# Reworking the tensor engine's warm-up matmuls at kernel start and at the layer boundary, with the start-up order of input loads and of the root diagonals

A Trainium2 kernel in raw Bass, reviewed for correctness before it was run.

## The reference

~~~python
import math
import jax, jax.numpy as jnp
from jax import lax
import numpy as np
D_MODEL = 1024
BATCH = 1
SEQ = 512
DEPTH = 2
DEC_BATCH = 8
DEC_SEQ = 8
PAST_LEN = 256
PAGE_SIZE = 128
D_MIX = D_MODEL
D_A = D_MIX // 2
H_A = 8
DH_A = D_A // H_A
CHUNK = 128
D_B = D_MIX - D_A
H_B = 4
DV = D_B // H_B
DK = DV // 2
D_QK = H_B * 2 * DK
D_IN = 2 * D_A + 2 * D_QK + D_B
Q_BLOCK = 128
ATTN_SCALE = DK ** -0.5
NEG_INF = -1e30
N_GROUPS = 4
E_PER = 4
N_EXP = N_GROUPS * E_PER
TOP_K = 2
D_E = 256
EPS = 1e-6
kernel_name = "hymba_chunkmlp_diffattn_hmoe_step"
def rmsnorm(x, g):
    xf = x.astype(jnp.float32)
    y = xf * lax.rsqrt(jnp.mean(xf * xf, axis=-1, keepdims=True) + EPS)
    return y.astype(x.dtype) * g
def in_proj(x, g1, w_in, av_g, qn_g, kn_g):
    b, t, _ = x.shape
    z = rmsnorm(x, g1) @ w_in
    a = jax.nn.gelu(z[..., :2 * D_A])
    u = a[..., :D_A]
    va = rmsnorm(a[..., D_A:], av_g)
    q = z[..., 2 * D_A:2 * D_A + D_QK].reshape(b, t, H_B, 2, DK)
    k = z[..., 2 * D_A + D_QK:2 * D_A + 2 * D_QK].reshape(b, t, H_B, 2, DK)
    vb = z[..., 2 * D_A + 2 * D_QK:].reshape(b, t, H_B, DV)
    return u, va, rmsnorm(q, qn_g), rmsnorm(k, kn_g), vb
def masked_ws(ws):
    tril = jnp.tril(jnp.ones((CHUNK, CHUNK), dtype=bool))
    return jnp.where(tril[None], ws, jnp.zeros_like(ws))
def chunk_mix_prompt(va, ws_m, bs):
    b, t, _ = va.shape
    vc = va.reshape(b, t // CHUNK, CHUNK, H_A, DH_A)
    s = jnp.einsum('hts,bcshd->bcthd', ws_m, vc) + bs.T[None, None, :, :, None]
    return s.reshape(b, t, D_A)
def chunk_mix_sample(va, ws_m, bs):
    b, n, _ = va.shape
    vs = va.reshape(b, n, H_A, DH_A)
    s = jnp.einsum('hts,bshd->bthd', ws_m[:, :n, :n], vs) + bs[:, :n].T[None, :, :, None]
    return s.reshape(b, n, D_A)
def diff_lambda(lq1, lk1, lq2, lk2, lam_init):
    f = jnp.float32
    return (jnp.exp(jnp.sum(lq1.astype(f) * lk1.astype(f))) -
            jnp.exp(jnp.sum(lq2.astype(f) * lk2.astype(f))) + lam_init)
def diff_core(q, k, v, mask, lam):
    s = jnp.einsum('bqhmd,bkhmd->bhmqk', q, k).astype(jnp.float32) * ATTN_SCALE
    s = jnp.where(mask[None, None, None], s, NEG_INF)
    p = jax.nn.softmax(s, axis=-1)
    a = p[:, :, 0] - lam * p[:, :, 1]
    return jnp.einsum('bhqk,bkhd->bqhd', a.astype(v.dtype), v)
def attn_prompt(q, k, v, lam):
    b, t = q.shape[:2]
    kpos = jnp.arange(t)
    def blk(i):
        qs = lax.dynamic_slice_in_dim(q, i * Q_BLOCK, Q_BLOCK, axis=1)
        qpos = i * Q_BLOCK + jnp.arange(Q_BLOCK)
        return diff_core(qs, k, v, kpos[None, :] <= qpos[:, None], lam)
    o = lax.map(blk, jnp.arange(t // Q_BLOCK))
    return jnp.moveaxis(o, 0, 1).reshape(b, t, H_B, DV)
def attn_sample(q, k_new, v_new, k_past, v_past, lam):
    n = q.shape[1]
    past = k_past.shape[1]
    k_all = jnp.concatenate([k_past, k_new], axis=1)
    v_all = jnp.concatenate([v_past, v_new], axis=1)
    mask = jnp.concatenate([jnp.ones((n, past), dtype=bool),
                            jnp.tril(jnp.ones((n, n), dtype=bool))], axis=1)
    return diff_core(q, k_all, v_all, mask, lam)
def merge_out(u, s_a, o_b, on_g, lam_init, w_out):
    b, t, _ = u.shape
    a_out = u * s_a
    b_out = (rmsnorm(o_b, on_g) * (1.0 - lam_init)).reshape(b, t, D_B)
    return jnp.concatenate([a_out, b_out], axis=-1) @ w_out
def hier_moe(x, g2, r_g, r_e, w_gate, w_up, w_down):
    b, t, d = x.shape
    h = rmsnorm(x, g2).reshape(b * t, d)
    pg = jax.nn.softmax((h @ r_g).astype(jnp.float32), axis=-1)
    gi = jnp.argmax(pg, axis=-1)
    gw = jnp.max(pg, axis=-1)
    le = (h @ r_e).astype(jnp.float32).reshape(-1, N_GROUPS, E_PER)
    le_sel = jnp.take_along_axis(le, gi[:, None, None], axis=1)[:, 0]
    tw, ti = lax.top_k(jax.nn.softmax(le_sel, axis=-1), TOP_K)
    tw = tw / jnp.sum(tw, axis=-1, keepdims=True)
    eidx = gi[:, None] * E_PER + ti
    gates = jnp.sum(jax.nn.one_hot(eidx, N_EXP, dtype=jnp.float32) * (gw[:, None] * tw)[..., None], axis=1)
    hg = jnp.einsum('nd,edf->nef', h, w_gate)
    hu = jnp.einsum('nd,edf->nef', h, w_up)
    a = jax.nn.silu(hg) * hu * gates.astype(h.dtype)[..., None]
    return jnp.einsum('nef,efd->nd', a, w_down).reshape(b, t, d)
def setup_inputs(seed: int = 0) -> dict:
    key = jax.random.key(seed)
    ks = jax.random.split(key, 26)
    n_pages = PAST_LEN // PAGE_SIZE
    n_used = DEC_BATCH * n_pages
    n_pool = n_used + n_used // 4
    f = jnp.float32
    nrm = lambda k, shape, s: jax.random.normal(k, shape, f) * s
    gain = lambda k, shape: 1.0 + 0.02 * jax.random.normal(k, shape, f)
    page_table = jax.random.permutation(ks[4], n_pool)[:n_used].reshape(DEC_BATCH, n_pages).astype(jnp.int32)
    return {
        "x_prompt": nrm(ks[0], (BATCH, SEQ, D_MODEL), 1.0),
        "x_sample": nrm(ks[1], (DEC_BATCH, DEC_SEQ, D_MODEL), 1.0),
        "cache_k": nrm(ks[2], (DEPTH, n_pool, PAGE_SIZE, H_B, 2 * DK), 1.0),
        "cache_v": nrm(ks[3], (DEPTH, n_pool, PAGE_SIZE, H_B, DV), 1.0),
        "page_table": page_table,
        "norm1_g": gain(ks[5], (DEPTH, D_MODEL)),
        "w_in": nrm(ks[6], (DEPTH, D_MODEL, D_IN), D_MODEL ** -0.5),
        "a_vnorm_g": gain(ks[7], (DEPTH, D_A)),
        "a_ws": nrm(ks[8], (DEPTH, H_A, CHUNK, CHUNK), CHUNK ** -0.5),
        "a_bs": 1.0 + nrm(ks[9], (DEPTH, H_A, CHUNK), 0.02),
        "qn_g": gain(ks[10], (DEPTH, DK)),
        "kn_g": gain(ks[11], (DEPTH, DK)),
        "lam_q1": nrm(ks[12], (DEPTH, DK), 0.1),
        "lam_k1": nrm(ks[13], (DEPTH, DK), 0.1),
        "lam_q2": nrm(ks[14], (DEPTH, DK), 0.1),
        "lam_k2": nrm(ks[15], (DEPTH, DK), 0.1),
        "b_onorm_g": gain(ks[16], (DEPTH, DV)),
        "w_out": nrm(ks[17], (DEPTH, D_MIX, D_MODEL), D_MIX ** -0.5),
        "norm2_g": gain(ks[18], (DEPTH, D_MODEL)),
        "router_g": nrm(ks[19], (DEPTH, D_MODEL, N_GROUPS), D_MODEL ** -0.5),
        "router_e": nrm(ks[20], (DEPTH, D_MODEL, N_EXP), D_MODEL ** -0.5),
        "w_gate": nrm(ks[21], (DEPTH, N_EXP, D_MODEL, D_E), D_MODEL ** -0.5),
        "w_up": nrm(ks[22], (DEPTH, N_EXP, D_MODEL, D_E), D_MODEL ** -0.5),
        "w_down": nrm(ks[23], (DEPTH, N_EXP, D_E, D_MODEL), D_E ** -0.5),
    }
def reference(x_prompt, x_sample, cache_k, cache_v, page_table, norm1_g, w_in, a_vnorm_g, a_ws, a_bs,
              qn_g, kn_g, lam_q1, lam_k1, lam_q2, lam_k2, b_onorm_g, w_out, norm2_g,
              router_g, router_e, w_gate, w_up, w_down):
    xp, xs = x_prompt, x_sample
    db, n_new = xs.shape[:2]
    past_len = page_table.shape[1] * cache_k.shape[2]
    kp_rows, vp_rows, ks_rows, vs_rows, cv_rows = [], [], [], [], []
    for l in range(DEPTH):
        lam_init = 0.8 - 0.6 * math.exp(-0.3 * l)
        lam = diff_lambda(lam_q1[l], lam_k1[l], lam_q2[l], lam_k2[l], lam_init)
        ws_m = masked_ws(a_ws[l])
        u, va, q, k, vb = in_proj(xp, norm1_g[l], w_in[l], a_vnorm_g[l], qn_g[l], kn_g[l])
        s_a = chunk_mix_prompt(va, ws_m, a_bs[l])
        o_b = attn_prompt(q, k, vb, lam)
        xp = xp + merge_out(u, s_a, o_b, b_onorm_g[l], lam_init, w_out[l])
        xp = xp + hier_moe(xp, norm2_g[l], router_g[l], router_e[l], w_gate[l], w_up[l], w_down[l])
        kp_rows.append(k.reshape(k.shape[0], k.shape[1], H_B, 2 * DK))
        vp_rows.append(vb)
        u, va, q, k, vb = in_proj(xs, norm1_g[l], w_in[l], a_vnorm_g[l], qn_g[l], kn_g[l])
        s_a = chunk_mix_sample(va, ws_m, a_bs[l])
        k_past = cache_k[l][page_table].reshape(db, past_len, H_B, 2, DK)
        v_past = cache_v[l][page_table].reshape(db, past_len, H_B, DV)
        o_b = attn_sample(q, k, vb, k_past, v_past, lam)
        xs = xs + merge_out(u, s_a, o_b, b_onorm_g[l], lam_init, w_out[l])
        xs = xs + hier_moe(xs, norm2_g[l], router_g[l], router_e[l], w_gate[l], w_up[l], w_down[l])
        ks_rows.append(k.reshape(db, n_new, H_B, 2 * DK))
        vs_rows.append(vb)
        cv_rows.append(va)
    k_prompt = jnp.stack(kp_rows)
    v_prompt = jnp.stack(vp_rows)
    k_sample = jnp.stack(ks_rows)
    v_sample = jnp.stack(vs_rows)
    chunk_v_sample = jnp.stack(cv_rows)
    return (xp, xs, k_prompt, v_prompt, k_sample, v_sample, chunk_v_sample)
_drawn_inputs = setup_inputs
def setup_inputs(seed=0):
    import zlib
    import numpy as np
    out = dict(_drawn_inputs(seed))
    spreads = {}
    factors = {'a_vnorm_g': 8.108, 'a_bs': 9.624, 'b_onorm_g': 2.966, 'norm2_g': 4.162}
    for name, (base, spread) in spreads.items():
        noise = np.random.default_rng([zlib.crc32(name.encode()), seed]).standard_normal(out[name].shape)
        drawn = base * np.exp(spread * noise) if base else spread * noise
        out[name] = __import__('jax').numpy.asarray(drawn.astype(out[name].dtype))
    for name, factor in factors.items():
        out[name] = (out[name] * factor).astype(out[name].dtype)
    return out
~~~

## The kernel before

This version passed the check below.

Parts that the change does not touch are left out, as marked.

~~~python
import math
from contextlib import ExitStack, contextmanager
import numpy as np
import concourse.bass as bass
from concourse import mybir
ALU = mybir.AluOpType
ACT = mybir.ActivationFunctionType
AX = mybir.AxisListType
F32 = mybir.dt.float32
BF16 = mybir.dt.bfloat16
P = 128
L = 2
D = 1024
KD = D // P
NT = 5
TP = 4
TOK = NT * P
SEQ = (0, 1, 2, TP, TP - 1)
LOW, HIGH = slice(0, P // 2), slice(P // 2, P)
NB, NS = 8, 8
NROW = NB * NS
H = 4
DK, DV = 64, 128
HA, DHA = 8, 64
PAGES = 2
NPOOL = 20
E, G, EG = 16, 4, 4
DE = 256
NR = G + E
EPS = 1e-6
SCALE = DK ** -0.5
W = 512
HALF = KD // 2
PIECE = HALF * W
RING = 6
N_IN = 10
N_OUT = 4
N_DENSE = N_IN + N_OUT
PER_EXPERT = 3
BUFFERS = RING + 4
W_LAYER = N_DENSE + E * PER_EXPERT
EXTRA = 12
PER_LAYER = W_LAYER + EXTRA * PER_EXPERT
SKIP = 65536.0
CREDIT = 8
_PAR = [("g2", KD), ("qn", 1), ("on", 1), ("keep", 1), ("init", 1), ("kn", DK), ("av", W),
        ("lam", 4 * DK), ("bs", 4 * P), ("router", KD * 20)]
PAR = {}
# ... lines 49 to 52 left out
NPAR = _at
C_ID, C_CAUSAL, C_BATCH, C_SPREAD, C_FIRST = (slice(i * P, (i + 1) * P) for i in range(5))
NC32 = 8 * P + 64 + NT * 4 + 32 + E * E + 3 * E
C_TRI = slice(5 * P, 7 * P)
C_IOTA = slice(7 * P, 8 * P + 64)
C_ROWS = slice(8 * P + 64, 8 * P + 64 + NT * 4)
C_SLOTS = slice(C_ROWS.stop, C_ROWS.stop + 32)
C_CLASS = slice(C_SLOTS.stop, C_SLOTS.stop + E * E)
C_TIE, C_BASE, C_CAP = (slice(C_CLASS.stop + i * E, C_CLASS.stop + (i + 1) * E) for i in range(3))
C_MAP0, C_MAP1 = slice(4 * P + 16, 4 * P + 17), slice(4 * P + 17, 4 * P + 18)
B_ID, B_CAUSAL = slice(0, P), slice(P, 2 * P)
B_SWAP, B_SWAP_CAUSAL = slice(2 * P, 3 * P), slice(3 * P, 4 * P)
PAIRS = NB // 2
STILL = 3
CLASSES = [[0], [1], [2], [e for e in range(STILL, E) if e % EG != EG - 1], [e for e in range(E) if e % EG == EG - 1]]
FIRST_PLACE = [0, 1, 2, STILL, E - G]
SLOTS = [[(0, 0, 128)], [(1, 0, 128)], [(2, 0, 128)], [(3, 0, 128)], [(7, 0, 96), (3, P, 32)], [(4, 0, 128)], [(9, 0, 64), (10, 0, 64)], [(5, 0, 128)],
         [(6, 0, 128)], [(11, 0, 64), (15, 0, 64)], [(8, 0, 96), (12, P, 32)], [(12, 0, 128)], [(13, 0, 128)], [(14, 0, 128)]]
NSLOT = len(SLOTS)
B_SAMPLE = slice(4 * P, 4 * P + PAIRS * P)
B_ONES, B_BEFORE, B_FOLD = (slice((4 + PAIRS + i) * P, (5 + PAIRS + i) * P) for i in range(3))
# ... lines 74 to 103 left out
TURNS = {"extra": EXTRA // 2 - 1}
# ... lines 105 to 151 left out
def program(nc, totals, d):
    Count.loops, Count.every, Count.layer = [], [], 0
    with ExitStack() as ctx:
        def sb(name, shape, dt=F32):
            return ctx.enter_context(nc.sbuf_tensor(name, shape, dt))
        def count(name, start=0, answers=None):
            return Count(ctx.enter_context(nc.semaphore(name)), name, totals, start, answers)
        h_rows = nc.dram_tensor("h_rows", [TOK, D], F32).ap()
        y_rows = nc.dram_tensor("y_rows", [2 * TOK, D], F32).ap()
# ... lines 161 to 210 left out
        M = sb("M", [P, NT * E], BF16)
# ... lines 212 to 223 left out
        ps = ctx.enter_context(nc.psum_tensor("ps", [P, 8, 512], F32))
# ... lines 225 to 234 left out
        FIRST = {"S0": 0, "J": 1, "T0": 2, "T1": 3, "S1": 4, "I": 5, "O": 6, "F": 7}
# ... lines 236 to 250 left out
        pool_passed = ctx.enter_context(nc.semaphore("pool_passed"))
# ... lines 252 to 260 left out
        passed = {e: ctx.enter_context(nc.semaphore(f"passed_{e}")) for e in ("sp", "act", "dve", "pe")}
        block = ctx.enter_context(nc.Block())
        GROUPS = [range(0, 1), range(1, 2), range(2, 3), range(3, 7), range(7, 11), range(11, NSLOT)]
        GROUPS += [range(E + 4 * i, E + 4 * i + 4) for i in range(EXTRA // 4)]
        EXTRA_AT = {"e": W_LAYER, "x": W_LAYER + 2 * PER_EXPERT}
        INDEX_AT = {1: 3, 3: 4, 5: 5, 7: 6, 9: 7, 11: 8}
        PLACES_AT = {1: 3, 3: 4, 5: 5, 6: 6, 8: 7, 10: 8}
        LAST = [n for n, parts in enumerate(SLOTS) if parts[0][0] >= E - G][0]
        LOW_AT = {LAST + 1: (0, 1), LAST + 2: (2, 3, 4)}
        def last_slot(b, below=NSLOT):
            return max(n for n in range(below) if n % 2 == b)
        def shares(n):
# ... lines 273 to 282 left out
        USES = []
# ... lines 284 to 288 left out
        LOADS = list(dict.fromkeys(part for part, _ in USES))
        assert len(LOADS) == E * PER_EXPERT
        PIECE_AT = {part: N_DENSE + j for j, part in enumerate(LOADS)}
        LAST_USE = {part: where for part, where in USES}
        PASSED = list(dict.fromkeys(where for _, where in USES))
        FREED = {where: [part for part in LOADS if LAST_USE[part] == where] for where in PASSED}
        GONE = [part for where in PASSED for part in FREED[where]]
        STEADY, EXTRA_BUFFERS = (6, 5, 7, 4, 8, 9, 2, 0, 3, 1), (2, 3, 6, 7, 8, 9)
        AHEAD = [4, 0, 5, 1, 2, 3]
        FIRST_OTHER = [j for j, c in enumerate(STEADY) if c >= RING][0]
# ... lines 299 to 301 left out
        SLOT = [*((i if i < N_IN else i + 2) % RING for i in range(N_DENSE)), *(holds[part] for part in LOADS), *(EXTRA_BUFFERS[j % RING] for j in range(EXTRA * PER_EXPERT))]
# ... lines 303 to 312 left out
        LARGE = {0: [("u", 2)], 1: [("u", 3)], 2: [("us", 0)], 4: [("va", 0)], 6: [("va", 1)], 8: [("va", 2)], 10: [("va", 3)],
                 12: [("y", (0, 0))], 14: [("y", (1, 0))]}
        EARLY = 1
        SMALL = {3: [("ss", 0)], 5: [("pT", 0)], 6: [("so", 0)], 7: [("ss", 1)], 9: [("pT", 1), ("mix", 0)], 10: [("so", 1)],
                 11: [("ss", 2)], 13: [("pT", 2), ("mix", 1)], 14: [("so", 2), ("mix", 2)], 15: [("ss", 3)],
                 16: [("mix", 3)], 17: [("pT", 3), ("wsS", 0)], 18: [("so", 3), ("mix", 4)]}
        FOLD_AT = {n - 1: g for n, works in SMALL.items() for name, g in works if name == "pT"}
        STEPS = TP * H + 3
        SAMPLE_IN = {"kv": "J", "qva": "S0"}
        SAMPLE_OUT = "J"
        HEADS_IN = ("T0", "T1", "O", "T0", "T1")
        def spare_turn(n):
            return f"T{(n + 1) % 2}"
        OT = {t: spare_turn(4 * t + 9) if t < TP - 1 else f"T{t % 2}" for t in range(NT)}
        SO_AT = {g: spare_turn(n) for n, works in SMALL.items() for name, g in works if name == "so"}
        PT_STEPS = [n for n, works in SMALL.items() for name, _ in works if name == "pT"]
        PT_AT = {g: spare_turn(n) for n, works in SMALL.items() for name, g in works if name == "pT"}
        def extra_slots(eng, name):
            eng.wait_ge(*dve_s.at("flags"))
            eng.sem_inc(passed[name], 1)
            return eng.value_load(flags[0:1, 0:1], min_val=0, max_val=EXTRA)
        @block.sync
        def _(sp):
            for c in [*read.values(), piece_used, kc_used, vc_used, x_ready, *hs_used]:
                sp.sem_inc(c.sem, c.begin)
            def x_load(t):
                n = NROW if t == TP else P
                sp.dma_start(x[0:n, t, :], d["xs"] if t == TP else d["xp"][t * P:(t + 1) * P, :]).then_inc(*x_in[t].inc(by=16))
            x_load(0)
            sp.dma_start(c32[:, C_ID], d["c32"][:, C_ID]).then_inc(*id_in.inc(by=16))
            sp.dma_start(g1_sb[:, :, :], d["g1"]).then_inc(*g1_in.inc(by=16))
            for l in layers():
                expert_at = {}
                for i in [*(AHEAD if l else range(RING)), *range(RING, W_LAYER)]:
                    if l * PER_LAYER + freed_before(i) + CREDIT > 0:
                        sp.wait_ge(piece_used.sem, l * PER_LAYER + (freed_before(i) + CREDIT))
                    if i == 1 and l == 0:
                        x_load(1)
                    if i == 2 and l == 0:
                        for t in range(2, NT):
                            x_load(t)
                        sp.dma_start(c32[:, P:NC32], d["c32"][:, P:NC32]).then_inc(*c32_in.inc(by=16))
                        sp.dma_start(cat_cols[:, 0:NC16], d["c16"]).then_inc(*c16_in.inc(by=16))
                    elif i == 2:
                        Count.layer = l - 1
                        sp.wait_ge(*high_in[TP].at("high"))
                        Count.layer = l
                    if i == N_DENSE:
                        sp.wait_ge(*full["O"].at("o", TP - 1))
                        sp.wait_ge(*full[SO_AT[3]].at("so", 3))
                    if i == N_DENSE + FIRST_OTHER:
                        sp.wait_ge(*k_stored.at("k"))
                        sp.wait_ge(*v_stored.at("v"))
                    if i == N_DENSE + BUFFERS - RING + 2:
                        for b in range(2):
                            sp.wait_ge(*hs_in[b].at("hs", "m", b))
                    at = l * W_LAYER + i
                    if i >= N_DENSE:
# ... lines 371 to 383 left out
                    e = sp.value_load(flags[0:1, bass.DynSlice(number + 1, 1)] if key == "x" else flags[0:1, number + 1:number + 2], min_val=0, max_val=E - 1)
                    for j in range(PER_EXPERT):
                        i = EXTRA_AT[key] + b * PER_EXPERT + j
                        sp.wait_ge(piece_used.sem, l * PER_LAYER + q * (2 * PER_EXPERT) + (max(i - RING + 1, W_LAYER) + CREDIT))
                        sp.dma_start(piece(i),
                                     d["w"][bass.DynSlice(l * W_LAYER + e * PER_EXPERT + (N_DENSE + j), 1), :, :].rearrange("a p n -> (a p) n")
                                     ).then_inc(*landed[SLOT[i]].inc("w", i, by=16))
                extras(sp, n_extra, load, arrivals=landed)
            for t in range(NT):
                n = NROW if t == TP else P
                sp.wait_ge(x_ready.sem, L * NT + t + 1)
                sp.dma_start(d["ys"] if t == TP else d["yp"][t * P:(t + 1) * P, :], x[0:n, t, :]).then_inc(*stored.inc(by=16))
            sp.wait_ge(stored.sem, stored.now())
            sp.wait_ge(*v_stored.at("v"))
            sp.wait_ge(*va_stored.at("va"))
            sp.wait_ge(*k_stored.at("k"))
        @block.gpsimd
        def _(pool):
            nc.gpsimd.memset(half[:, :], -0.5).then_inc(*pool_c.inc())
            pool.dma_start(pages[:, :], d["pages"]).then_inc(*pages_in.inc(by=16))
            def wait(sem, value):
                pool.wait_ge(sem, value)
                pool.sem_inc(pool_passed, 1)
            def rsqrt(dst, src, n, size, label, at=slice(0, P)):
                wait(pool_c.sem, pool_c.now())
                nc.gpsimd.tensor_scalar(stat["ms"][at, 0:n], src, 1.0 / size, EPS, ALU.mult, ALU.add).then_inc(*pool_c.inc())
                wait(pool_c.sem, pool_c.now())
                nc.gpsimd.tensor_tensor(dst, stat["ms"][at, 0:n], half[at, 0:n], ALU.pow).then_inc(*pool_c.inc(*label))
            def cache_load(b, l, buffer, table, arrived, used, view):
                wait(used.sem, l * NB + (b + 1))
                for g in range(PAGES):
                    page = pool.value_load(pages[0:1, b * PAGES + g:b * PAGES + g + 1], min_val=0, max_val=NPOOL - 1)
                    pool.dma_start(buffer(b % 2, g), view(d[table][bass.DynSlice(l * NPOOL + page, 1)])).then_inc(*arrived[b % 2].inc("kv", b, by=16))
            def keys_load(b, l):
                cache_load(b, l, lambda c, g: kc[:, c, :, g * P:(g + 1) * P], "ck", kc_in, kc_used, lambda a: a.rearrange("a p h t -> (a p) h t"))
            def values_load(b, l):
                cache_load(b, l, lambda c, g: vc[:, c, g, :], "cv", vc_in, vc_used, lambda a: a.rearrange("a p n -> (a p) n"))
            for l in layers():
                if l:
                    Count.layer = l - 1
                    wait(*read["J"].at("actT", "x", 1))
                    Count.layer = l
                pool.dma_start(par[:, :], d["par"][bass.DynSlice(l, 1), :, :].rearrange("a p n -> (a p) n")).then_inc(*par_in.inc("par", by=16))
                for t in range(NT):
                    wait(*act_s.at("ss1", t))
                    rsqrt(stat["rs"][:, t:t + 1], stat["ss"][:, t:t + 1], 1, D, ("rs1", t))
                    if t == 2:
                        pool.dma_start(ws[:, :, :], d["ws"][bass.DynSlice(l, 1), :, :, :].rearrange("a p h t -> (a p) h t")).then_inc(*ws_in.inc("ws", by=16))
# ... lines 432 to 492 left out
                def scatter(b, index, key, landed):
                    wait(*read["O"].at("down", *key))
                    rows = y_rows[0:TOK, :] if key[0] == "m" and key[1] >= LAST else y_rows
                    pool.indirect_dma_start(rows, bass.IndirectOffsetOnAxis(index, 0), y_sb[:, b, :], None,
                                            bounds_check=rows.shape[0] - 1, oob_is_err=False).then_inc(*landed.inc("y", *key, by=16))
                wait(*h_stored.at("h", SEQ[-1]))
                def gather_main(m):
                    wait(*dve_s.at("rows", min(g for g, es in enumerate(GROUPS) if m in es)))
                    gather(m % 2, igat[:, m:m + 1], ("m", m), hs_in[m % 2])
                for m in range(3):
                    gather_main(m)
                for n in range(NSLOT):
                    if n + 3 < NSLOT:
                        gather_main(n + 3)
                    if n == NSLOT - 2:
                        wait(*dve_s.at("flags"))
                        wait(*dve_s.at("idx", len(GROUPS) - 1))
# ... lines 510 to 512 left out
                        for b in (1, 0):
                            only_if(pool, n_extra > b, first_extra, uncounted=hs_inx)
                    scatter(n % 2, isca[:, n:n + 1], ("m", n), y_out[n % 2])
                def move(key, b, number, q):
                    def rows_at(table, more, c):
                        if key == "e":
                            return table[:, number + E + more:number + E + more + 1]
                        nc.gpsimd.tensor_copy(icur[:, b, c:c + 1], table[:, bass.DynSlice(number + (E + more), 1)]).then_inc(*pool_c.inc())
                        wait(pool_c.sem, pool_c.now())
                        return icur[:, b, c:c + 1]
                    def next_in():
# ... lines 524 to 529 left out
                    only_if(pool, n_extra > number + 2, next_in, uncounted=hs_inx)
                extras(pool, n_extra, move, uncounted=[*hs_inx, *y_outx])
        ATT = [(i, h) for i in range(TP) for h in range(H)]
        @block.tensor
        def _(pe):
            pending = []
            def mm(out, lhsT, rhs, start=True, stop=True, inc=None, tr=False, loose=False):
                if tr:
                    ins = pe.transpose(out, lhsT, rhs)
                else:
                    ins = pe.matmul(out, lhsT, rhs, start=start, stop=stop, skip_group_check=loose)
                if inc:
                    ins.then_inc(*inc)
                elif pending:
                    c, label = pending.pop(0)
                    ins.then_inc(*c.inc(*label))
            def claim(u):
                pe.wait_ge(read[u].sem, full[u].now(1))
            def keep_busy(n):
                claim("J")
                for _ in range(n):
                    pe.matmul(bank("J")[:, 0:P], ident, ident)
            def turn_half(stage, t, hf):
                rows = x[:, t, :]
                u = f"T{hf}"
                claim(u)
                for j in range(HALF):
                    k = hf * HALF + j
                    mm(bank(u)[:, j * P:(j + 1) * P], rows[:, k * P:(k + 1) * P], ident, tr=True,
                       inc=full[u].inc(stage, t, hf) if j == HALF - 1 else None)
            def turn_rows(stage, t, ready):
                pe.wait_ge(*ready)
                for hf in range(2):
                    turn_half(stage, t, hf)
            gathered = [pe.alloc_register(f"gathered{b}") for b in range(2)]
            for reg in gathered:
                pe.reg_mov(reg, 0)
            pe.wait_ge(id_in.sem, 16)
            keep_busy(12)
            for l in layers():
                if l:
                    Count.layer = l - 1
                    pe.wait_ge(*y_out[(NSLOT - 1) % 2].at("y", "m", NSLOT - 1))
                    Count.layer = l
                    keep_busy(9)
                def turn_input(t):
                    if l == 0:
                        pe.wait_ge(*dve_s.at("blank"))
                        pe.wait_ge(x_in[t].sem, 16)
                    turn_rows("h1", t, (x_ready.sem, l * NT + (t + 1)))
                def arrived(i):
                    pe.wait_ge(*landed[SLOT[i]].at("w", i))
                def rows(name, c):
                    for t in range(TP):
                        u = f"S{t % 2}"
                        if c > 0:
                            claim(u)
                        else:
                            if t == 0:
                                turn_input(0)
                            claim(u)
                            for hf in range(2):
                                pe.wait_ge(*read[f"T{hf}"].at("h1", t, hf))
# ... lines 593 to 600 left out
                def sample_rows(name, low, high):
                    u = SAMPLE_IN[name]
                    claim(u)
                    if name == "kv":
                        for hf in range(2):
# ... lines 606 to 615 left out
                def turn_heads(name, src, ready):
                    for t in range(NT):
                        pe.wait_ge(*ready(t))
                        u = HEADS_IN[t]
                        claim(u)
                        n = NROW if t == TP else P
                        for h in range(H):
                            mm(bank(u)[:, h * P:h * P + n], src[0:n, t, h * P:(h + 1) * P], ident[0:n, 0:n], tr=True,
                               inc=full[u].inc(name, t) if h == H - 1 else None)
                rows("k", 0)
                pe.wait_ge(*dve_s.at("diagonals"))
                for t in range(NT):
                    u, n = ("T0", P) if t < TP else ("T1", NROW)
# ... lines 629 to 953 left out
        def _(act):
# ... lines 955 to 960 left out
            for reg in scattered:
                act.reg_mov(reg, 0)
            act.wait_ge(pool_c.sem, 1)
            for l in layers():
                nc.scalar.activation(scratch["ss1"][:, 0:1], half[:, 0:1], ACT.Square).then_inc(*act_s.inc("table"))
                def square(stage, t, first=False):
                    if not first:
# ... lines 968 to 975 left out
                def square_heads(name, t, u, at):
                    if t >= 2:
                        act.wait_ge(*dve_s.at("ss" + name, t - 2))
                    elif name == "q":
                        act.wait_ge(*dve_s.at("ssk", NT - 1))
                    nc.scalar.activation(sqj[at, t % 2, :], bank(u)[at, :], ACT.Square, scale=stat["rs"][at, t:t + 1]).then_inc(*act_s.inc("sq", name, t))
                def evacuate(name, dst):
                    for t in range(TP):
                        u = f"S{t % 2}"
                        act.wait_ge(*full[u].at("z", name, t))
                        act.wait_ge(*pool_c.at("rs1", t))
                        if name in "kq":
                            square_heads(name, t, u, slice(0, P))
                        nc.scalar.mul(dst[:, t, :], bank(u), stat["rs"][:, t:t + 1]).then_inc(*read[u].inc("z", name, t))
                        if name == "k" and t + 3 < NT:
                            square_first(t + 3)
                evacuate("k", kva)
                evacuate("v", v)
                act.wait_ge(*full["J"].at("z", "kv"))
                act.wait_ge(*pool_c.at("rs1", TP))
                nc.scalar.copy(stat["rs"][HIGH, TP:TP + 1], stat["rs"][LOW, TP:TP + 1]).then_inc(*act_s.inc("rs1"))
                square_heads("k", TP, "J", LOW)
                nc.scalar.mul(kva[LOW, TP, :], bank("J")[LOW, :], stat["rs"][LOW, TP:TP + 1])
                act.wait_ge(*act_s.at("rs1"))
                nc.scalar.mul(v[HIGH, TP, :], bank("J")[HIGH, :], stat["rs"][HIGH, TP:TP + 1]).then_inc(*read["J"].inc("z", "kv"))
                evacuate("q", qz)
                act.wait_ge(*full["S0"].at("z", "qva"))
                square_heads("q", TP, "S0", LOW)
                nc.scalar.mul(qz[LOW, TP, :], bank("S0")[LOW, :], stat["rs"][LOW, TP:TP + 1])
                nc.scalar.activation(kva[HIGH, TP, :], bank("S0")[HIGH, :], ACT.Gelu_apprx_tanh, scale=stat["rs"][HIGH, TP:TP + 1]).then_inc(*read["S0"].inc("z", "qva"))
                act.wait_ge(*read["S0"].at("z", "qva"))
                nc.scalar.activation(o_sb[HIGH, 0, 0:W], kva[HIGH, TP, :], ACT.Square, accum_out=stat["ssa"][HIGH, TP:TP + 1]).then_inc(*act_s.inc("ssa", TP))
                def large(name, j):
# ... lines 1009 to 1018 left out
                    if j == 0:
                        act.wait_ge(*k_stored.at("k"))
                        act.wait_ge(*dve_s.at("ssq", NT - 1))
                    nc.scalar.activation(kva[:, j, :], bank("F"), ACT.Gelu_apprx_tanh, scale=stat["rs"][:, j:j + 1]).then_inc(*read["F"].inc(name, j))
                    act.wait_ge(*read["F"].at(name, j))
                    if j >= 2:
# ... lines 1025 to 1039 left out
                def probs(n):
# ... lines 1041 to 1044 left out
                    for m in range(2):
                        c = 2 * (n % 4) + m
                        ins = nc.scalar.activation(e_sb[:, n % 2, m, 0:(i + 1) * P], bank(f"S{n % 2}", m)[:, 0:(i + 1) * P], ACT.Exp,
                                                   bias=stat["nb"][:, c:c + 1], scale=SCALE,
                                                   accum_out=stat["sm"][:, c:c + 1])
                    ins.then_inc(*read[f"S{n % 2}"].inc("s", n))
                def probs_turned(n):
                    i, h = ATT[n]
# ... lines 1053 to 1055 left out
                def exp_table():
                    nc.scalar.activation(stat["tab"], half[:, 0:1], ACT.Exp).then_inc(*act_s.inc("table"))
                def sample_probs(g):
                    act.wait_ge(*dve_s.at("nbs", g))
                    nc.scalar.activation(es[:, g % 2, :], bank("F")[:, 0:3 * P], ACT.Exp, bias=stat["nbs"][:, g:g + 1], scale=SCALE,
                                         accum_out=stat["sms"][:, g:g + 1]).then_inc(*read["F"].inc("ss", g))
                def sample_turned(g, u):
                    act.wait_ge(*full[u].at("pT", g))
                    for c in range(2):
                        ins = nc.scalar.copy(aTs[:, c, :, :, c * NS:(c + 1) * NS],
                                             bank(u)[:, 0:3 * 64].rearrange("p (j h b t) -> p b j h t", j=3, h=H, b=2)[:, c])
                    ins.then_inc(*read[u].inc("pT", g))
                def sample_values(g, u):
                    act.wait_ge(*full[u].at("so", g))
# ... lines 1070 to 1088 left out
                for m, t in enumerate(SEQ):
# ... lines 1090 to 1092 left out
                    if m:
                        store_rows(SEQ[m - 1])
                act.wait_ge(*pool_c.at("rs2", TP - 1))
                nc.scalar.mul(hn2[:, TP - 1, :], x[:, TP - 1, :], stat["rs"][:, TP - 1:TP]).then_inc(*act_s.inc("hn2"))
                act.wait_ge(*act_s.at("hn2"))
                store_rows(TP - 1, scaled=True)
# ... lines 1099 to 1106 left out
                def result(b, key, reused):
                    act.wait_ge(*full["O"].at("down", *key))
                    if reused:
                        act.wait_ge(*y_out[b].at("y", "m", last_slot(b) if key[0] in "ex" else key[1] - 2))
                    nc.scalar.copy(y_sb[:, b, :], ps[:, 6:8, :].rearrange("p a n -> p (a n)")).then_inc(*read["O"].inc("down", *key))
                for n in range(NSLOT + 1):
# ... lines 1113 to 1116 left out
                    if n in LOW_AT:
                        for b in range(2):
                            act.wait_ge(*y_out[b].at("y", "m", last_slot(b, LAST)))
                        for t in LOW_AT[n]:
                            rows = NROW if t == TP else P
# ... lines 1122 to 1135 left out
                def scattered_mains():
                    for b in range(2):
                        act.wait_ge(*y_out[b].at("y", "m", last_slot(b)))
                    act.wait_ge(*full["O"].at("down", "x", 1))
                def load_again():
# ... lines 1141 to 1154 left out
        def _(dve):
            vec = nc.vector
            def link(ins):
                ins.then_inc(*dve_c.inc())
                dve.wait_ge(dve_c.sem, dve_c.now())
            vec.memset(x[NROW:P, TP, :], 0.0)
# ... lines 1161 to 1169 left out
            def norm_tile(stage, stage_r, gain):
                def scaled(t):
                    dve.wait_ge(*pool_c.at(stage_r, t))
                    vec.tensor_scalar(hn2[:, t, :] if stage == "h2" else hn[:, t % 2, :], x[:, t, :], stat["rs"][:, t:t + 1], None, ALU.mult).then_inc(*dve_s.inc("hn" + stage[1], t))
                def turned(t, halves=(0, 1)):
                    for hf in halves:
                        dve.wait_ge(*full[f"T{hf}"].at("x" if stage == "h2" else stage, t, hf))
                        g = gain[:, hf * HALF:(hf + 1) * HALF].unsqueeze(2).to_broadcast([P, HALF, P])
                        vec.tensor_tensor(hT[:, hf * HALF:(hf + 1) * HALF, t * P:(t + 1) * P],
                                          bank(f"T{hf}").rearrange("p (j t) -> p j t", j=HALF), g, ALU.mult).then_inc(*read[f"T{hf}"].inc("x" if stage == "h2" else stage, t, hf))
                return scaled, turned
            def groups(ap, n, w):
                return ap.rearrange("p (n w) -> p n w", n=n)
            def wide(ap, n, w):
                return ap.unsqueeze(2).to_broadcast([P, n, w])
            def across(ap, n, w):
                return ap.unsqueeze(1).to_broadcast([P, n, w])
            for l in layers():
                def sums(name, t):
                    dve.wait_ge(*act_s.at("sq", name, t))
                    if name == "q":
                        dve.wait_ge(dve_c.sem, dve_c.now())
                    vec.tensor_reduce(stat["ssk"][:, 8 * t:8 * t + 8], groups(sqj[:, t % 2, :], 8, DK), AX.X, ALU.add).then_inc(*dve_s.inc("ss" + name, t))
                if l == 0:
                    dve.wait_ge(g1_in.sem, 16)
                    scaled, turned = norm_tile("h1", "rs1", g1_sb[:, 0, :])
                    for t in range(NT):
                        if t == NT - 1:
                            sums("k", 0)
                        turned(t)
                    sums("k", 1)
                    constants()
                vec.memset(ones, 1.0)
                for t in range(NT):
                    dve.wait_ge(*pool_c.at("rs1", t))
                    ins = vec.tensor_scalar(diagonals[:, t * P:(t + 1) * P], ident, stat["rs"][:, t:t + 1], None, ALU.mult)
                ins.then_inc(*dve_s.inc("diagonals"))
                dve.wait_ge(*par_in.at("par"))
                dve.wait_ge(*ws_in.at("ws"))
                vec.tensor_tensor(ws[:, :, :], ws[:, :, :], across(c32[:, C_CAUSAL], HA, P), ALU.mult).then_inc(*dve_s.inc("ws"))
                lam = par[:, PAR["lam"]]
                for i in range(2):
                    link(vec.tensor_tensor(tmp[:, i * DK:(i + 1) * DK], lam[:, 2 * i * DK:(2 * i + 1) * DK], lam[:, (2 * i + 1) * DK:(2 * i + 2) * DK], ALU.mult))
                vec.tensor_reduce(stat["lam"][:, 0:2], groups(tmp[:, 0:2 * DK], 2, DK), AX.X, ALU.add).then_inc(*dve_s.inc("lamdot"))
                dve.wait_ge(*full["T0"].at("roots"))
                vec.tensor_copy(roots[:, 0:TP * P], bank("T0")).then_inc(*read["T0"].inc("roots"))
                dve.wait_ge(*full["T1"].at("roots"))
                vec.tensor_copy(roots[:, TP * P:TP * P + NROW], bank("T1")[:, 0:NROW]).then_inc(*read["T1"].inc("roots"))
                link(vec.memset(hn[:, 0, :], 0.0))
                for t in range(2, NT):
                    sums("k", t)
                for t in range(NT):
                    dve.wait_ge(*pool_c.at("rsk", t))
                    dve.wait_ge(*(read[f"S{t % 2}"].at("z", "k", t) if t < TP else read["J"].at("z", "kv")))
                    at, n = (slice(0, P), P) if t < TP else (LOW, NROW)
# ... lines 1225 to 1229 left out
                for t in range(NT):
                    dve.wait_ge(*pool_c.at("rsq", t))
                    dve.wait_ge(*(read[f"S{t % 2}"].at("z", "q", t) if t < TP else read["S0"].at("z", "qva")))
                    at, n = (slice(0, P), P) if t < TP else (LOW, NROW)
# ... lines 1234 to 1249 left out
                def sample_queries():
                    for m in range(2):
                        for c in range(2):
                            r, at = slice(m * DK, (m + 1) * DK), 2 * NS * c + NS * m
                            ins = vec.tensor_copy(qS[r, :, :, at:at + NS].rearrange("p (g c) h t -> p c g h t", c=2)[:, c],
                                                  qT[r, :, TP * P:TP * P + NROW].rearrange("p h (g c t) -> p c g h t", c=2, t=NS)[:, c])
                    ins.then_inc(*dve_s.inc("qS"))
                dve.wait_ge(*act_s.at("lamexp"))
                link(vec.tensor_tensor(stat["lam"][:, 2:3], stat["lam"][:, 1:2], stat["lam"][:, 0:1], ALU.subtract))
# ... lines 1259 to 1261 left out
                def scale_va(t):
                    dve.wait_ge(*pool_c.at("rsa", t))
                    at = HIGH if t == TP else slice(0, P)
                    vec.scalar_tensor_tensor(kva[at, t, :], kva[at, t, :], stat["rsa"][at, t:t + 1], par[at, PAR["av"]],
# ... lines 1266 to 1323 left out
                def head_scale(t):
                    o = groups(o_sb[:, t % 2, :] if t < TP else oS[:, :], H, DV)
                    dve.wait_ge(*pool_c.at("rso", t))
                    vec.tensor_tensor(o, o, wide(stat["rso"][:, 4 * t:4 * t + 4], H, DV), ALU.mult).then_inc(*dve_s.inc("o", t))
                def head_turned(t):
# ... lines 1329 to 1346 left out
                def add_out(n, t):
                    u = "F" if t < EARLY else f"S{n}"
                    dve.wait_ge(*full[u].at("y", n, t))
                    cols = x[:, t, n * W:(n + 1) * W]
                    vec.tensor_tensor(cols, cols, bank(u), ALU.add).then_inc(*read[u].inc("y", n, t))
                def add_sample_out():
                    dve.wait_ge(*full[SAMPLE_OUT].at("y", 0, TP))
                    for n, at in enumerate((LOW, HIGH)):
                        cols = x[LOW, TP, n * W:(n + 1) * W]
                        ins = vec.tensor_tensor(cols, cols, bank(SAMPLE_OUT)[at, :], ALU.add)
                    ins.then_inc(*read[SAMPLE_OUT].inc("y", 0, TP))
                VA_AT = {2: [4], 5: [0], 7: [1], 9: [2], 11: [3]}
                for n in range(STEPS):
# ... lines 1360 to 1405 left out
                def chosen(t):
# ... lines 1407 to 1425 left out
                    if t == TP:
                        link(ins)
                        ins = vec.memset(M[NROW:P, mine], 0.0)
                    ins.then_inc(*dve_s.inc("M", t))
                    dve.wait_ge(*dve_s.at("M", t))
                    link(vec.tensor_copy(selA[:, mine], M[:, mine]))
# ... lines 1432 to 1436 left out
                    vec.tensor_copy(rows_of[:, t, 0:STILL, 3], selB[:, mine][:, 0:STILL])
                def places(cols, label):
                    for at in cols:
                        ins = vec.scalar_tensor_tensor(R[:, at], bank("I")[:, at], 1.0, M[:, at], ALU.add, ALU.mult)
                    ins.then_inc(*read["I"].inc("ranks", label))
                    dve.wait_ge(*read["I"].at("ranks", label))
                iota = c32[:, C_IOTA]
                place = R.rearrange("p (t e) -> p t e", t=NT)
                def hot(s, tiles, label=None):
                    n = tiles.stop - tiles.start
                    ins = vec.tensor_tensor(onehot[:, s % 4, tiles, :], place[:, tiles, s].unsqueeze(2).to_broadcast([P, n, P]), across(iota[:, 0:P], n, P), ALU.is_equal)
                    if label is not None:
                        ins.then_inc(*dve_s.inc("onehot", label))
                add_out(0, 1)
                turned(0)
# ... lines 1452 to 1509 left out
                def index(g):
# ... lines 1511 to 1515 left out
                    vec.tensor_scalar(igat[:, s0:s0 + n], work[:, 0:n], SKIP, None, ALU.add).then_inc(*dve_s.inc("rows", g))
                    vec.scalar_tensor_tensor(work[:, 4:4 + n], cols[:, :, 3], float(TOK), work[:, 0:n], ALU.mult, ALU.add).then_inc(*read["I"].inc("idx", g))
                    dve.wait_ge(*read["I"].at("idx", g))
                    vec.tensor_scalar(isca[:, s0:s0 + n], work[:, 4:4 + n], SKIP, None, ALU.add).then_inc(*dve_s.inc("idx", g))
                    dve.wait_ge(*dve_s.at("idx", g))
                def main_group(g):
                    for s in GROUPS[g]:
                        for at, pos, first in shares(s):
                            ins = one_hot(s, at, placed_by[:, :, pos], first)
                    ins.then_inc(*dve_s.inc("onehot", g))
                def extra_group(g):
                    for s in GROUPS[g]:
# ... lines 1528 to 1537 left out
                        else:
                            ins.then_inc(*dve_s.inc("onehot", g))
                def logits_down():
                    dve.wait_ge(*pool_c.at("rs2", SEQ[-1]))
                    link(vec.tensor_tensor(lg[:, :, :], lg[:, :, :], wide(stat["rs"], NT, NR), ALU.mult))
                    link(vec.tensor_copy(stat["ex"].rearrange("p (t n) -> p t n", t=NT), lg[:, :, G:NR]))
# ... lines 1544 to 1673 left out
_SHAPES = [("yp", (4 * P, D)), ("ys", (NROW, D)), ("kp", (L, TP, P, W)), ("vp", (L, TP, P, W)), ("ks", (L, NROW, W)),
# ... lines 1675 to 1759 left out
def build(nc, arrays, totals):
    d = {n: nc.dram_tensor(f"in_{n}", v.shape, mybir.dt.from_np(v.dtype), kind="ExternalInput").ap() for n, v in arrays.items()}
    for n, shape in _SHAPES:
        d[n] = nc.dram_tensor(f"out_{n}", shape, F32, kind="ExternalOutput").ap()
# ... lines 1764 to 1778 left out
~~~

## The change

The change aims to have the tensor engine's clock released earlier and kept released. At kernel start the filler matmuls use the `half` tile, which is ready before the identity arrives. At the layer boundary thirty filler matmuls begin straight after the expert phase, rather than nine after the last scatter. The vector engine builds the root diagonals before it unpacks the constants, and the loads of `x` tiles 1 to 4 are grouped behind the first two weight pieces.

~~~diff
--- before.py
+++ after.py
@@ -345,12 +345,10 @@
                 expert_at = {}
                 for i in [*(AHEAD if l else range(RING)), *range(RING, W_LAYER)]:
                     if l * PER_LAYER + freed_before(i) + CREDIT > 0:
                         sp.wait_ge(piece_used.sem, l * PER_LAYER + (freed_before(i) + CREDIT))
-                    if i == 1 and l == 0:
-                        x_load(1)
                     if i == 2 and l == 0:
-                        for t in range(2, NT):
+                        for t in range(1, NT):
                             x_load(t)
                         sp.dma_start(c32[:, P:NC32], d["c32"][:, P:NC32]).then_inc(*c32_in.inc(by=16))
                         sp.dma_start(cat_cols[:, 0:NC16], d["c16"]).then_inc(*c16_in.inc(by=16))
                     elif i == 2:
@@ -398,9 +396,9 @@
             sp.wait_ge(*va_stored.at("va"))
             sp.wait_ge(*k_stored.at("k"))
         @block.gpsimd
         def _(pool):
-            nc.gpsimd.memset(half[:, :], -0.5).then_inc(*pool_c.inc())
+            nc.gpsimd.memset(half[:, :], -0.5).then_inc(*pool_c.inc("half"))
             pool.dma_start(pages[:, :], d["pages"]).then_inc(*pages_in.inc(by=16))
             def wait(sem, value):
                 pool.wait_ge(sem, value)
                 pool.sem_inc(pool_passed, 1)
@@ -544,12 +542,13 @@
                     c, label = pending.pop(0)
                     ins.then_inc(*c.inc(*label))
             def claim(u):
                 pe.wait_ge(read[u].sem, full[u].now(1))
-            def keep_busy(n):
-                claim("J")
+            def keep_busy(n, u="J", operand=ident):
+                claim(u)
+                cols = operand.shape[-1]
                 for _ in range(n):
-                    pe.matmul(bank("J")[:, 0:P], ident, ident)
+                    pe.matmul(bank(u)[0:cols, 0:cols], operand, operand)
             def turn_half(stage, t, hf):
                 rows = x[:, t, :]
                 u = f"T{hf}"
                 claim(u)
@@ -563,16 +562,14 @@
                     turn_half(stage, t, hf)
             gathered = [pe.alloc_register(f"gathered{b}") for b in range(2)]
             for reg in gathered:
                 pe.reg_mov(reg, 0)
+            pe.wait_ge(*pool_c.at("half"))
+            keep_busy(18, operand=half[:, :])
             pe.wait_ge(id_in.sem, 16)
-            keep_busy(12)
             for l in layers():
                 if l:
-                    Count.layer = l - 1
-                    pe.wait_ge(*y_out[(NSLOT - 1) % 2].at("y", "m", NSLOT - 1))
-                    Count.layer = l
-                    keep_busy(9)
+                    keep_busy(30, "F")
                 def turn_input(t):
                     if l == 0:
                         pe.wait_ge(*dve_s.at("blank"))
                         pe.wait_ge(x_in[t].sem, 16)
@@ -1189,22 +1186,26 @@
                     dve.wait_ge(*act_s.at("sq", name, t))
                     if name == "q":
                         dve.wait_ge(dve_c.sem, dve_c.now())
                     vec.tensor_reduce(stat["ssk"][:, 8 * t:8 * t + 8], groups(sqj[:, t % 2, :], 8, DK), AX.X, ALU.add).then_inc(*dve_s.inc("ss" + name, t))
+                def root_diagonals():
+                    vec.memset(ones, 1.0)
+                    for t in range(NT):
+                        dve.wait_ge(*pool_c.at("rs1", t))
+                        ins = vec.tensor_scalar(diagonals[:, t * P:(t + 1) * P], ident, stat["rs"][:, t:t + 1], None, ALU.mult)
+                    ins.then_inc(*dve_s.inc("diagonals"))
                 if l == 0:
                     dve.wait_ge(g1_in.sem, 16)
                     scaled, turned = norm_tile("h1", "rs1", g1_sb[:, 0, :])
                     for t in range(NT):
                         if t == NT - 1:
                             sums("k", 0)
                         turned(t)
                     sums("k", 1)
+                    root_diagonals()
                     constants()
-                vec.memset(ones, 1.0)
-                for t in range(NT):
-                    dve.wait_ge(*pool_c.at("rs1", t))
-                    ins = vec.tensor_scalar(diagonals[:, t * P:(t + 1) * P], ident, stat["rs"][:, t:t + 1], None, ALU.mult)
-                ins.then_inc(*dve_s.inc("diagonals"))
+                else:
+                    root_diagonals()
                 dve.wait_ge(*par_in.at("par"))
                 dve.wait_ge(*ws_in.at("ws"))
                 vec.tensor_tensor(ws[:, :, :], ws[:, :, :], across(c32[:, C_CAUSAL], HA, P), ALU.mult).then_inc(*dve_s.inc("ws"))
                 lam = par[:, PAR["lam"]]
~~~

## The check

The check is the build for the chip, then a run in the instruction-level simulator with its race detector on. The run must end, and the outputs must be finite and agree with the reference within bounds. The ways it can end:

A. it passes
B. a data race: two accesses to the same memory (SBUF, PSUM or DRAM) that nothing orders, a PSUM bank conflict among them
C. a semaphore race: a wait that different increments can meet, or an increment or clear that is not ordered with a wait and can change what the wait sees
D. deadlock or hang: instructions wait on each other for ever, whether the build finds the cycle, the simulator stops, or the run times out
E. NaN or inf turns up in an output or on the way
F. wrong values: finite, but they differ from the reference by more than the check allows
G. a read of memory that was never written or still holds another tile's data, or an access out of bounds
H. the build refuses the kernel: no space, an operand or instruction that the hardware rules do not allow, or a check of the builder such as low-precision accumulation
I. the chip stops the program with an error

## The review, before the run

**Layer-boundary filler (highest risk).** The old code waited for `y_out[...].at("y", "m", NSLOT - 1)` and then wrote bank J under `claim("J")`. The new code runs `keep_busy(30, "F")` with no other wait.

- `FIRST` puts O at bank 6 and F at bank 7.
- In the expert phase the O output is two banks wide. `result` copies `ps[:, 6:8, :]` into `y_sb` and answers only with `read["O"].inc("down", *key)`.
- `claim("F")` waits for `read["F"].sem` against `full["F"].now(1)`. The F labels shown are attention-phase work and the early `y` tiles, so this claim can be met long before the expert phase ends.
- The fillers write partitions 0 to 127, columns 0 to 127 of bank 7. These are columns 512 to 639 of the down output that ScalarE must still copy for slot 13 or for the last extra.
- PE order places the fillers after the down matmuls. It does not place them after ScalarE's copy.
- The removed wait did order them for the main slots. Pool's scatter waits `read["O"].at("down", *key)`, so the scatter's completion implies that the copy was done.

The Trainium skill's PSUM page says that a TensorE write and a ScalarE read in one bank and quadrant at once is a collision, and that `first_mm` clears bits and overwrites. The damage would therefore be real, not only a complaint of the detector.

One thing could close this. When extras are skipped, PE has to make up the counts of `full["O"]`. If that unseen code first waits for `read["O"]`, the fillers are ordered after the copy. No line shown does so. The `passed` increments in `extra_slots` follow a wait on `flags`, not the completion of a copy. This place deserves the least trust.

**Start-up filler.** PE waits `pool_c.at("half")`. The memset is the first increment of `pool_c`, the same value 1 that ScalarE already awaits. The label is recorded and looked up outside the layer loops of two successive blocks, so its layer state should match. `half[:, :]` is wholly written and no later write to it is shown. The product is `cols` by `cols` in bank J, and `claim("J")` needs only SP's initial credit. `half`'s definition is not shown; as the exponent tile of `rsqrt` it should be narrow, well below 128 columns. The value is 128 × 0.25 = 32, finite and never read.

**Identity.** `pe.wait_ge(id_in.sem, 16)` still precedes every transpose. Layer 1's fillers read `ident` after it too.

**`root_diagonals` before `constants()`.** It reads `ident`. DVE has already waited on `full["T0"]` and `full["T1"]` from transposes issued after PE's `id_in` wait, so the load is ordered. `rs1` for tiles 3 and 4 needs `square_first` inside ScalarE's `evacuate("k")`. Those calls come at t = 0 and 1, and the DVE work they need is done earlier, so there is no cycle. `sums("k", 0)` and `sums("k", 1)` still precede it, which frees both `sqj` halves for t = 2 and 3. What remains is aliasing between `diagonals` or `ones` and memory that `constants()` touches. The `hn[:, 0, :]` memset after the roots are copied suggests scratch in `hn`, not the `cat_cols` staging. Layer 1 keeps its order.

**Counts.** `diagonals` is incremented once per layer in either branch. Fillers increment nothing, so `full` and `read` totals are unchanged. The `pool_c` total is unchanged.

**SP loads.** Each tile still loads once: tile 0 first, then 1 to 4 at i = 2. Each has its own `x_in[t]`. Pieces 0 and 1 do not depend on tile 1, so nothing deadlocks.

**Later layer-1 work on PE.** `turn_rows` waits `x_ready` before it claims T0 or T1, so dropping the scatter wait exposes only the fillers. Later F groups are PE writes in program order.

Chances: A 0.41, B 0.50, C 0.02, D 0.02, E 0.005, F 0.02, G 0.01, H 0.01, I 0.005.

Forecast: B

## The result

The version failed with a data race.

~~~text
PsumBankConflict: PSUM bank conflict (core 0): PE WRITE(ps) and the earlier Activation READ(ps) both use PSUM bank 7, partitions 0-31, and nothing orders them: the earlier instruction is Activation instruction #184 and engine PE is only synchronized with Activation instructions through #183. Two engines may not access one 2048-byte PSUM bank within the same 32-partition quadrant at the same time, reads included and whether or not their bytes overlap (here partitions 0-127 on Activation and 0-127 on PE): the bank is one single-ported RAM per partition and the hardware does not arbitrate. On trn2 the NEFF runs to completion and NRT reports TRAINIUM_NC_ERROR_TYPE_PSUM_COLLISION (NRT_EXEC_COMPLETED_WITH_ERR, code 1004), a colliding read can return corrupted data and a colliding Activation or DVE write is mostly dropped; measured for every pairing of a PE write, an Activation read or write and a DVE read or write in one block, clean across quadrants and across banks. Order the two with a semaphore wait, or put them on different banks. (neuron-cc's scheduler fences such pairs, in a pass concourse does not run; Tile serializes the accesses to each PSUM bank.)
Prior Instruction I-9072 : ACT TensorCopy wait:S[y_out1]>=96 out=[dt.float32@hn_set+1024:[[2048, 128], [1, 1024]]] in=[dt.float32@ps_set+3072:[[4096, 128], [1, 1024]]]  update:S[read_O]++1
Current Instruction I-6330 :  PE Matmult wait:S[read_F]>=22 out=[dt.float32@ps_set+3584:[[4096, 128], [1, 128]]] in=[dt.float32@c32_set:[[1444, 128], [1, 128]], dt.float32@c32_set:[[1444, 128], [1, 128]]] start_tensor_calc=True stop_tensor_calc=True tile_size=(128, 128) tile_position=(0, 0) 
  F
~~~

## The repair

A later version passed the same check. Against the failing version:

~~~diff
--- before.py
+++ after.py
@@ -562,19 +562,19 @@
                     turn_half(stage, t, hf)
             gathered = [pe.alloc_register(f"gathered{b}") for b in range(2)]
             for reg in gathered:
                 pe.reg_mov(reg, 0)
             pe.wait_ge(*pool_c.at("half"))
             keep_busy(18, operand=half[:, :])
             pe.wait_ge(id_in.sem, 16)
             for l in layers():
                 if l:
-                    keep_busy(30, "F")
+                    keep_busy(30, "I")
                 def turn_input(t):
                     if l == 0:
                         pe.wait_ge(*dve_s.at("blank"))
                         pe.wait_ge(x_in[t].sem, 16)
                     turn_rows("h1", t, (x_ready.sem, l * NT + (t + 1)))
                 def arrived(i):
                     pe.wait_ge(*landed[SLOT[i]].at("w", i))
                 def rows(name, c):
                     for t in range(TP):
~~~

## Why

**The fault.** At the layer boundary the failing version replaced a wait on the last main scatter and nine fillers in bank J with one line: `keep_busy(30, "F")`. That changed both the bank and the ordering.

`FIRST` gives O bank 6 and F bank 7. The down-projection result is two banks wide, however: ScalarE evacuates it in `result` with `nc.scalar.copy(y_sb[:, b, :], ps[:, 6:8, :]...)`. So F's bank is also the second half of O. The copy is announced only on `read["O"].inc("down", *key)`. The only wait in `keep_busy` itself is `claim("F")`, which waits for `read["F"].sem`. No F answer comes from that copy, so the claim can be met while the copy is still pending.

**The message, number by number.**
- The ScalarE source starts at `ps_set+3072`. With 512 fp32 per bank, 3072 / 512 = 6, and 1024 elements cover banks 6 and 7.
- The PE output starts at `ps_set+3584`. 3584 / 512 = 7, and 128 columns stay inside bank 7.
- Both span partitions 0-127, so they share every quadrant. The tool names the first.
- The matmul waits `S[read_F]>=22`, while the copy updates `S[read_O]++1`. The copy does not update the semaphore that the matmul waits on.
- The copy waits `S[y_out1]>=96`. If `y_out[1]` starts at zero and gains 16 per scatter, 96 is six scatters. The odd slots 1, 3, 5, 7, 9 and 11 make six, and `result` for slot 13 waits for key 11. The copy is therefore slot 13's, the last main slot of layer 0, and the destination `hn_set+1024` fits `y_sb[:, 1, :]`.
- PE is synchronized with Activation through #183, and the copy is #184, so the order stops one instruction short.

The tool calls the copy the earlier instruction, so in this run it came first. Nothing forced that. If the fillers came first, they would overwrite columns 512 to 639 of slot 13's output.

**Why the earlier version was ordered.** PE waited for `y_out[(NSLOT - 1) % 2].at("y", "m", NSLOT - 1)`. Pool's `scatter` waits `read["O"].at("down", *key)`, which the copy increments. The chain from copy to scatter to `y_out` to PE put the copy before the fillers. Those fillers also wrote bank 1, which the copy does not read.

**The repair.** Its one changed line is `keep_busy(30, "I")`. I is bank 5, which `ps[:, 6:8, :]` does not touch, so the copy and the fillers no longer share a bank. `claim("I")` waits for the readers that answer on `read["I"]`, which in the printed code are DVE's `places` and `index`. This is a cure: it removes the shared bank and also the chance of overwriting the result. The scatter wait was not restored, and the run passed without it, so the missing wait alone was not the fault.

The start-up filler on `half`, the `"half"` label, the grouped `x_load` calls and `root_diagonals` are unchanged in the passing version. They had nothing to do with the failure.

**Not settled.** `bank(f"S{n % 2}", m)` suggests that S1 with m = 1 also reaches bank 5. What orders that use against the fillers is not all printed, and only the passing run speaks for it. What PE executes between slot 13's down matmuls and the fillers is not printed either. Keeping F and adding a wait for the `read["O"]` count that the last such copy reaches should also order the two (not run).

## On a chip

Yes, it could do harm on a chip: the Trainium skill's PSUM page says that a TensorE write and a ScalarE read of one bank and quadrant at once raise `PSUM_COLLISION`, with the run completing as status 1004 and the read mostly returning wrong data. By the code, fillers that landed before the copy would also replace part of the last slot's output with products of the identity. Whether the timing on silicon makes the two overlap was not run.

## The review in hindsight

The review was right. The deciding step was setting the width of `ps[:, 6:8, :]` against `FIRST`, which puts F at bank 7, and then noticing that `claim("F")` and the copy use different semaphores. Tracing the removed wait back through Pool's scatter to `read["O"]` showed what order had been lost.

It left open whether the copy belonged to slot 13 or to the last extra; the count of 96 points to slot 13. It also held 0.41 for a pass, on the chance that code not printed makes PE wait for `read["O"]` first. The run shows no such wait covering this copy. That reserve was fair, since those lines are left out. Its remark that dropping the scatter wait exposes only the fillers agrees with the repair, which does not restore the wait.

## What to carry to other kernels

When work moves to another PSUM bank, list every access that covers that bank by address, including wide ones that run over from a neighbouring name; a claim on one name's semaphore does not by itself cover a reader that answers on another's. When a wait is removed, follow it back through the engines and write down each order it carried indirectly. Filler matmuls whose results are discarded are still PSUM writes, and can collide with or overwrite live data.
